# A change to a kernel

A Trainium2 kernel in Tile. Each change is traced through the code before it is run; then its result is given, and at the end why.

## The inputs

From the reference program:

~~~python
D_MODEL = 2048
BATCH = 1
SEQ = 256
DEPTH = 2
N_MIXERS = 2
N_CONV_LAYERS = (DEPTH + N_MIXERS - 1) // N_MIXERS
N_ATTN_LAYERS = DEPTH // N_MIXERS
CONV_WIDTH = 31
DIFF_HEADS = 8
DIFF_HEAD_DIM = D_MODEL // (2 * DIFF_HEADS)
DIFF_V_DIM = 2 * DIFF_HEAD_DIM
D_FF = 4 * D_MODEL
ROPE_THETA = 10000.0
Q_BLOCK = 128
DEEPNORM_ALPHA = (2.0 * DEPTH) ** 0.25
DEEPNORM_BETA = (8.0 * DEPTH) ** -0.25
LN_EPS = 1e-5
RMS_EPS = 1e-5
LAMBDA_PARAM_STD = 0.1
MAX_POS_OFFSET = 1024
kernel_name = "hybrid_conformer_conv_diff_attn_deepnorm_adaln"
~~~

The reference program's inputs, by name, type and shape:

~~~text
x: float32 [1, 256, 2048]
c: float32 [1, 2048]
positions: int32 [1, 256]
ada_w: float32 [2, 2048, 12288]
ada_b: float32 [2, 12288]
ln_mix_g: float32 [2, 2048]
ln_mix_b: float32 [2, 2048]
ln_ffn_g: float32 [2, 2048]
ln_ffn_b: float32 [2, 2048]
conv_pw1_w: float32 [1, 2048, 4096]
conv_pw1_b: float32 [1, 4096]
conv_dw_w: float32 [1, 31, 2048]
conv_dw_b: float32 [1, 2048]
conv_ln_g: float32 [1, 2048]
conv_ln_b: float32 [1, 2048]
conv_pw2_w: float32 [1, 2048, 2048]
conv_pw2_b: float32 [1, 2048]
attn_qkv_w: float32 [1, 2048, 6144]
attn_lq1: float32 [1, 128]
attn_lk1: float32 [1, 128]
attn_lq2: float32 [1, 128]
attn_lk2: float32 [1, 128]
attn_subln_g: float32 [1, 256]
attn_o_w: float32 [1, 2048, 2048]
mlp_w1: float32 [2, 2048, 8192]
mlp_b1: float32 [2, 8192]
mlp_w2: float32 [2, 8192, 2048]
mlp_b2: float32 [2, 2048]
~~~

## The kernel

This version passes the check below. Parts that the changes do not touch are left out, as marked.

~~~python
import math
from contextlib import ExitStack
import numpy as np
import concourse.bass as bass
import concourse.tile as tile
from concourse import mybir
from concourse._compat import with_exitstack
from concourse.masks import make_identity
F32 = mybir.dt.float32
F32R = mybir.dt.float32r
I32 = mybir.dt.int32
AF = mybir.ActivationFunctionType
# ... lines 13 to 15 left out
P = 128
D = 2048
S = 256
NT = S // P
KC = D // P
DFF = 4 * D
NG = 512
CW = 31
PAD = CW - 1
HD = 128
DEPTH = 2
# ... lines 27 to 33 stand in the diff
EXTRA = ({}, {}, {}, {14: "D"}, {13: "D", 15: "D"},
         {0: "P", 2: "D", 4: "P", 6: "D", 8: "P", 10: "P", 12: "D", 14: "P"})
ADA_CONV = "DPDDPDDPDDPD"
FILL = (1, 1, 2, 2)
ADA_MLP = 66
ADA_WO = 8
ADA_T2 = 16
# ... lines 41 to 47 stand in the diff
M1 = (3,17)
LATE_AT = 7
GF_USE = (2,0,1,1)
ACT_B = (0, 2)
ACT_Q = (0,2)
# ... lines 53 to 58 left out
N_RAW = 4
N_SP = 4
# ... lines 61 to 75 left out
def trunk(
    ctx: ExitStack,
    tc: tile.TileContext,
    x, c, positions, ada_w, ada_b, ln_mix_g, ln_mix_b, ln_ffn_g, ln_ffn_b,
    conv_pw1_w, conv_pw1_b, conv_dw_w, conv_dw_b, conv_ln_g, conv_ln_b,
    conv_pw2_w, conv_pw2_b, attn_qkv_w, attn_lq1, attn_lk1, attn_lq2, attn_lk2,
    attn_subln_g, attn_o_w, mlp_w1, mlp_b1, mlp_w2, mlp_b2, inv_freq, out,
):
    nc = tc.nc
    const = ctx.enter_context(tc.tile_pool(name="const", bufs=1))
    big = ctx.enter_context(tc.tile_pool(name="big", bufs=1))
    wraw = ctx.enter_context(tc.tile_pool(name="wraw", bufs=N_RAW))
    wsp = ctx.enter_context(tc.tile_pool(name="wsp", bufs=N_SP))
    work = ctx.enter_context(tc.tile_pool(name="work", bufs=2))
# ... lines 90 to 92 left out
    araw = early.enter_context(tc.tile_pool(name="araw", bufs=2))
    econv = early.enter_context(tc.tile_pool(name="econv", bufs=1))
    late = {}
    ps_mm = ctx.enter_context(tc.tile_pool(name="ps_mm", bufs=4, space=PSUM))
    ps_tp = [early.enter_context(tc.tile_pool(name="ps_tp", bufs=3, space=PSUM))]
    ps_ada = early.enter_context(tc.tile_pool(name="ps_ada", bufs=1, space=PSUM))
    def tp_tile(name):
        return ps_tp[0].tile([P, 512], F32, tag="tp", name=name)
    def mm_bank(name):
        return ps_mm.tile([P, NG], F32, tag="mm", name=name)
# ... lines 103 to 108 left out
    def inv_sqrt(dst, src, n):
        nc.gpsimd.tensor_tensor(dst, src, neg_half.broadcast_to([P, n]), op=ALU.pow)
    def load_rows(rows_list, name, queue=None):
        rt = work.tile([P, P], F32, tag="S", name=f"rows_{name}", bufs=3)
        o = 0
        for r in rows_list:
            (queue or nc.scalar).dma_start(rt[o:o + r.shape[0], :], r)
# ... lines 116 to 149 left out
    def tick(n=1):
        ticks[0] += n
        due = [f for d, f in put_off if d <= ticks[0]]
        put_off[:] = [(d, f) for d, f in put_off if d > ticks[0]]
        for f in due:
            f()
        flush()
    def flush():
        while trailing:
            trailing.pop(0)()
# ... lines 160 to 163 left out
    def ada_raw(name):
        homes = {"first": ("own", "own", ux[:, :2048], ux[:, 2048:], conv_x[:, :2048]), "own": ("own",),
                 "conv": ("own", "weights"), "pw2": ("own", ux[:, 2048:], "own", conv_x[:, :2048])}[n_raw[1]]
        home = homes[n_raw[0] % len(homes)]
# ... lines 168 to 175 left out
    def slice_tiles(i, v, f0, nf):
        n0, w = (v * KC + f0) * P, nf * P
        per = 2048 // w
# ... lines 179 to 185 left out
    def ada_slice_dve_steps(i, v, f0, nf, m, first=True):
        st = {}
        load, per, w = slice_tiles(i, v, f0, nf)
# ... lines 189 to 221 left out
    def ada_slice_steps(i, v, f0, nf, m, first=False, apart=False):
        st = {}
        load, per, w = slice_tiles(i, v, f0, nf)
# ... lines 225 to 235 left out
        def step(a):
# ... lines 237 to 239 left out
            if a == 0:
                st["ps"] = ps_ada.tile([P, NG], F32, tag="ada", name=f"aps_{i}_{v}_{f0}")[:, :w]
            for kc in range(a * per, (a + 1) * per):
                r = 32 * (kc % 4)
                nc.tensor.matmul(st["ps"][r:r + 32, :], lhsT=condr[:, kc, :], rhs=wv[:, kc % per, :],
                                 start=(kc < 4), stop=(kc >= KC - 4))
# ... lines 246 to 256 left out
    def ada_both_steps(i, f0, nf, ms):
# ... lines 258 to 261 left out
        per = 2048 // wt
        av = ada_w[i].rearrange("(kc p) n -> p kc n", p=P)
        def load(b, k=None):
            t = ada_raw(f"aw_{i}_b{k}_{f0}_{b}")
            tv = t.rearrange("p (j n) -> p j n", n=wt)
            for n, (v, _) in enumerate(ms):
                if k in (None, n):
                    n0 = (v * KC + f0) * P
# ... lines 270 to 282 left out
                st["ps"] = [t[:, :wt]] if join else [t, tp_tile(f"apsb_{i}_{f0}")]
# ... lines 284 to 312 left out
    def ada_steps(i, v, q0=0, m=None):
        st = {}
        c0, nr = q0 * NG, 32 * (4 - q0)
        def step(kc):
            w = wraw.tile([P, 2048], F32, tag="raw", name=f"adaw_{i}_{v}_{kc}")[:, c0:]
# ... lines 318 to 324 left out
            if kc == KC - 1:
                st["m"] = m or mod_tile(i, v)
                def sums():
                    ps = tp_tile(f"adps_{i}_{v}")
# ... lines 329 to 346 left out
    ada_q, items, n_items, limit = [], [], [0, 0], [5]
# ... lines 348 to 367 left out
    def load_ahead():
        while n_items[1] < len(items) and n_items[1] - n_items[0] < limit[0]:
            mode, load, _ = items[n_items[1]]
            if n_raw[1] != mode:
                n_raw[:] = [0, mode]
            load()
            n_items[1] += 1
# ... lines 375 to 377 left out
    def ada_next(n=1):
        for _ in range(n):
            if n_items[0] < n_items[1]:
                items[n_items[0]][2]()
                used(1)
# ... lines 383 to 387 left out
    def pump_ada(n):
        for _ in range(n):
            if ada_q:
                ada_q.pop(0)()
    def need(*ivs):
        assert all(iv in mods for iv in ivs), ivs
    def hT_pair(tag, name):
        hi = big.tile([P, KC, S], F32R, tag=tag + "h", name=name + "_hi")
        lo = big.tile([P, KC, S], F32R, tag=tag + "l", name=name + "_lo")
        return hi, lo
    def put_split(pair, c0, n, s0, ns, src, eng=None, trail=False):
        hi, lo = pair
        h = hi[:, c0:c0 + n, s0:s0 + ns]
        l = lo[:, c0:c0 + n, s0:s0 + ns]
        nc.scalar.copy(h, src)
        def low():
            (eng or nc.vector).tensor_tensor(l, src, h.bitcast(F32), op=ALU.subtract)
        if trail:
            trailing.append(low)
        else:
            low()
    def to_featT(src, pair, mul, add, name, c2s):
        pts = {}
        for c2 in c2s:
            pts[c2] = tp_tile(f"{name}_t{c2}")
            for j in range(2):
                cc = 2 * c2 + j
                for t in range(NT):
                    nc.tensor.transpose(out=pts[c2][:, j * S + t * P: j * S + (t + 1) * P],
                                        in_=src[:, t, cc * P:(cc + 1) * P], identity=ident)
        def rest():
            for c2, pt in pts.items():
                h32 = work.tile([P, 2, S], F32, tag="B", name=f"{name}_h{c2}")
# ... lines 421 to 428 left out
                put_split(pair, 2 * c2, 2, 0, S, h32)
        return rest
    def feat_t(src, pair, mul, add, t, name):
        def block(b):
            pt = tp_tile(f"{name}_t{t}{b}")
            h32 = work.tile([P, 4, P], F32, tag="B", name=f"{name}_h{t}{b}")
            for j in range(4):
                cc = 4 * b + j
                nc.tensor.transpose(out=pt[:, j * P:(j + 1) * P], in_=src[:, t, cc * P:(cc + 1) * P],
# ... lines 438 to 446 left out
            flush()
            put_split(pair, 4 * b, 4, t * P, P, h32, eng=nc.gpsimd if b in POOL_LO else None, trail=True)
        return [lambda b=b: block(b) for b in range(4)] + [flush]
    raws = {}
    def load_raw(src, name):
        raw = wraw.tile([P, 2048], F32, tag="raw", name=f"w_{name}")
# ... lines 453 to 461 stand in the diff
        return [rw[:, q] for q in range(2)]
    def split_raw(rq, name):
        hi = wsp.tile([P, 1024], F32R, tag="whi", name=f"wh_{name}")
# ... lines 465 to 474 stand in the diff
    def mm_parts(pss, pair, parts, kc0, first, last):
        hi, lo = pair
        for a, (wh, wl) in enumerate(parts):
            kc = kc0 + a
            for t in range(NT):
                xh = hi[:, kc, t * P:(t + 1) * P]
                xl = lo[:, kc, t * P:(t + 1) * P]
                nc.tensor.matmul(pss[t], lhsT=xh, rhs=wh, start=(kc == first), stop=False)
                nc.tensor.matmul(pss[t], lhsT=xh, rhs=wl, start=False, stop=False)
                nc.tensor.matmul(pss[t], lhsT=xl, rhs=wh, start=False, stop=(kc == last))
    jobs, halves, split = [], [], []
    def add_group(key, pair, srcs, lead=False, tail=False, pump=None, start=None, pre_t=None, on_t=None,
                  only=None, prep=None, between=None, on_pool=(), bias=None):
        blocks = [[i] for i in range(len(srcs))]
        if lead:
            blocks[:2] = [[0, 1]]
        if tail:
            blocks[-2:] = [[len(srcs) - 2, len(srcs) - 1]]
        per = srcs[0].shape[1]
        for blk in blocks:
# ... lines 495 to 519 stand in the diff
            split.append([(hv[:, a, :], lv[:, a, :]) for a in range(per)])
            if q == 1 and pump is not None:
                pump()
    def run_jobs():
        banks, h = {}, 0
        for n, job in enumerate(jobs):
            if job["start"] is not None:
                job.pop("start")()
                job["start"] = None
            pair = job["pair"]()
            key, nk = job["key"], job["nk"]
            if job["kc0"] == 0:
                banks[key] = [mm_bank(f"{key}_ps{t}") for t in range(NT)]
            pss = banks[key]
            def half(j, t):
                steps = []
                kc0 = job["kc0"] + j * len(split[h])
                for a, (wh, wl) in enumerate(split[h + j]):
                    kc = kc0 + a
                    for tt in t:
                        if job["pre_t"] is not None and kc == 0 and (tt or not job["pre_done"]):
                            for f in job["pre_t"](tt):
                                f()
                        xh = pair[0][:, kc, tt * P:(tt + 1) * P]
                        xl = pair[1][:, kc, tt * P:(tt + 1) * P]
                        if kc == 0 and job["bias"] is not None:
                            for n, (sel, row) in enumerate(job["bias"]()):
                                nc.tensor.matmul(pss[tt], lhsT=sel, rhs=row, start=(n == 0), stop=False)
                        nc.tensor.matmul(pss[tt], lhsT=xh, rhs=wh, start=(kc == 0 and job["bias"] is None),
                                         stop=False)
                        nc.tensor.matmul(pss[tt], lhsT=xh, rhs=wl, start=False, stop=False)
                        nc.tensor.matmul(pss[tt], lhsT=xl, rhs=wh, start=False, stop=(kc == nk - 1))
                        if kc == nk - 1 and job["on_t"] is not None:
                            steps.append(lambda tt=tt: job["on_t"](tt, pss[tt]))
                return steps
            if job["n"] == 2:
                for j in range(2):
                    fetch(h + j + AHEAD)
                    for f in half(j, range(NT)):
# ... lines 559 to 580 stand in the diff
                            tail, feat = [], []
                            if nxt is not None and nxt["pre_t"] is not None:
# ... lines 583 to 600 stand in the diff
        a = 2048 // width
        return [v[:, k0 + i:k0 + i + a, n0:n0 + width] for i in range(0, nk, a)]
    def ln_finish(stats, scale, name):
        mv = small.tile([P, 2], F32, tag="mv", name=f"{name}_mv")
        nc.vector.bn_aggr(mv, stats)
# ... lines 606 to 616 left out
    def normalise(src, t, mv, rs, nb, js=range(4), on_act=False):
        for j in js:
            sl = slice(j * NG, (j + 1) * NG)
            if on_act:
                nc.scalar.activation(src[:, t, sl], src[:, t, sl], AF.Identity, scale=rs, bias=nb)
            else:
                nc.vector.tensor_scalar(src[:, t, sl], src[:, t, sl], mv[:, 0:1], rs, ALU.subtract, ALU.mult)
    def gate_bcast(m, name):
        if late:
            gb = late["pool"].tile([P, D], F32, tag="gb", name=name)
# ... lines 627 to 630 left out
        rows = work.tile([P, P], F32, tag="S", name=f"{name}_r", bufs=3)[:KC, :]
# ... lines 632 to 636 left out
    def bc_row(row, name, bt=None):
        if bt is None:
            bt = work.tile([P, NG], F32, tag="bc_b2", name=name, bufs=1)
# ... lines 640 to 642 left out
    def base_x(g_row, b_row, name, first, step):
        def quarter(q):
            sl = slice(q * NG, (q + 1) * NG)
            gbr = work.tile([P, 2, NG], F32, tag="bc_gb", name=f"{name}_gb{q}", bufs=1)
            gr = bc_row(g_row[sl], f"{name}_g{q}", gbr[:, 0, :])
            if b_row is not None:
                br = bc_row(b_row[sl], f"{name}_b{q}", gbr[:, 1, :])
                nc.gpsimd.tensor_scalar(br, br, ALPHA, 0.0, ALU.mult, ALU.add)
            for t in range(NT):
                nc.gpsimd.tensor_tensor(z[:, t, sl], z[:, t, sl], gr, op=ALU.mult)
                if b_row is not None:
                    nc.gpsimd.tensor_tensor(z[:, t, sl], z[:, t, sl], br, op=ALU.add)
        for q in range(4):
            defer(first + step * q, lambda q=q: quarter(q))
    def base_bias(m, b2, b, name, step):
# ... lines 658 to 662 left out
        rows = work.tile([P, P], F32, tag="S", name=f"{name}_r", bufs=3)[:KC, :]
# ... lines 664 to 694 left out
    XW = 2 * UW - 3
# ... lines 696 to 699 left out
    pw1v = conv_pw1_w[0].rearrange("(kc p) (h n) -> p kc h n", p=P, h=2)
    cs = [{} for _ in range(8)]
    def conv_shift(j, bs=range(4)):
        u = cs[j]["u"].rearrange("p n s -> p (n s)")
        for b in bs:
            for r in range(4):
                dst, src = xs_buf[j % 2][32 * r:32 * r + 32, b, :XW], u[32 * b:32 * b + 32, r:r + XW]
# ... lines 707 to 720 left out
        cs[j]["ps", n] = ps = tp_tile(f"cv_{j}_{n}")
# ... lines 722 to 737 left out
    def conv_stats(j, n):
        ch = 2 * j + n
        for t in range(NT):
            nc.vector.bn_stats(vst[t][:, ch, :], vtok[:, t, ch * P:(ch + 1) * P])
    def glu(j):
# ... lines 743 to 745 left out
        pa = mm_bank(f"pa_{j}")
        pg = mm_bank(f"pg_{j}")
        for cc in range(2):
            for t in range(NT):
# ... lines 750 to 755 left out
        for cc in range(2):
            ch = 2 * j + cc
            sg = work.tile([P, S], F32, tag="S", name=f"sg_{j}_{cc}", bufs=3)
# ... lines 759 to 762 left out
    hT = hT_pair("hT", "h0")
    mul = small.tile([P, KC], F32, tag="hmul", name="h0_mul")
    m_sc, m_sh = mod_tile(0, SC_M), mod_tile(0, SH_M)
    acc_sb = [work.tile([P, NT, NG], F32, tag="bc_gb", name="sums_0", bufs=1)]
    acc_sb += [vtok[:, :, q * NG:(q + 1) * NG] for q in range(4)]
    acc_sb += [work.tile([P, NT, NG], F32, tag="X", name=f"sums_{g}", bufs=3) for g in range(5, NGRP)]
    for g in range(NGRP):
        cs[g]["ut"] = [acc_sb[g][:, t, :] for t in range(NT)]
# ... lines 771 to 776 left out
    def tap_columns():
# ... lines 778 to 784 left out
        for b in range(4):
            for r in range(4):
                n4 = (CW - r + 3) // 4
                dst = wcv[32 * r:32 * r + 32, :, :n4, :, b]
                src = ptv[32 * b:32 * b + 32, :, r::4, :]
                if b:
                    nc.scalar.copy(dst, src)
                else:
                    nc.vector.tensor_copy(dst, src)
        nc.vector.tensor_reduce(eye, ident.rearrange("p (r c) -> p c r", c=32), axis=AX.X, op=ALU.add)
    def other_vectors(n):
        if n == 0:
            adab.append(as_cols(small_rows["adab1"], "adab1"))
        elif n == 1:
            cv.update(lnc=as_cols(small_rows["ln"], "ln"))
        elif n == 2:
            cv.update(b1c=as_cols(small_rows["b1"], "b1"))
        else:
            cv.update(subg=as_cols(small_rows["subg"], "subg"))
            nc.vector.tensor_scalar(cv["subg"], cv["subg"], 1.0 - LAMBDA_INIT, None, ALU.mult)
    engines = mybir.EngineType
    early_pe = tc.manual_schedule(engines={engines.PE})
# ... lines 807 to 813 stand in the diff
            sc, sh = both[:1], both[1:]
            ada_step.append([([], f) for f in both[2]])
            ada_end.append((both[3],))
        else:
            sc = ada_slice_dve_steps(0, SC_M, f0, nf, m_sc)
            sh = ada_slice_steps(0, SH_M, f0, nf, m_sh, True)
            ada_step.append([(sc[1][a], sh[1][a]) for a in range(len(sc[0]))])
            ada_end.append((sc[2], sh[2]))
        pair = [[("first", sc[0][a], None), ("first", sh[0][a], None)] for a in range(len(sc[0]))]
# ... lines 823 to 845 stand in the diff
            q = n_w[1]
            w_parts.append(split_raw(raw[q], f"{name}_{q}"))
# ... lines 848 to 853 stand in the diff
        fns = later[:]
        later.clear()
        for f in fns:
            f()
    def ada_pair(s):
        rows, sh_step = ada_step[s].pop(0)
        n = len(rows) // 2
        for f in rows[:n]:
            f()
        sh_step()
        def rest():
# ... lines 865 to 870 stand in the diff
        for t in range(NT):
            nc.scalar.activation(z[:, t, sl], z[:, t, sl], AF.Copy, scale=ALPHA)
    def end_ada(s):
        for f in ada_end[s]:
            f()
    def put_h1(s):
        c0 = SLICES[s][0]
        nc.vector.tensor_scalar(mul[:, c0:c0 + 1], m_sc[:, c0:c0 + 1], 1.0, None, ALU.add)
        pt = tp_tile(f"h0_t1_{c0}")
        for t in range(NT):
            nc.tensor.transpose(out=pt[:, t * P:(t + 1) * P], in_=z[:, t, c0 * P:(c0 + 1) * P], identity=ident)
        h32 = work.tile([P, 1, S], F32, tag="B", name=f"h0_h1_{c0}")
        nc.vector.tensor_scalar(h32[:, 0, :], pt[:, :S], mul[:, c0:c0 + 1], m_sh[:, c0:c0 + 1], ALU.mult, ALU.add)
        put_split(hT, c0, 1, 0, S, h32)
    def put_h(s, c2):
        f0, nf = SLICES[s]
        if nf == 1:
            return put_h1(s)
        if 2 * c2 == f0:
            nc.vector.tensor_scalar(mul[:, f0:f0 + nf], m_sc[:, f0:f0 + nf], 1.0, None, ALU.add)
        to_featT(z, hT, mul, m_sh, "h0", [c2])()
        if c2 % 2:
            later.append(lambda: alpha_x(c2 // 2))
    def add_up(g, s, pss):
        for t in range(NT):
            if s == 0 and t == 0:
                nc.scalar.copy(cs[g]["ut"][t], pss[t])
            elif s == 0:
                nc.vector.tensor_copy(cs[g]["ut"][t], pss[t])
# ... lines 900 to 916 stand in the diff
        pending()
    end_ada(0)
    put_h(0, 0)
    for _ in range(2):
        split_half()
    gate0 = {}
    bias0 = {}
    def pw2_bias():
        rows = work.tile([P, NG], F32, tag="bc_b2", name="pw2b", bufs=1)[0:4]
        with tc.issue_after(raws["dma"].ins):
            nc.sync.dma_start(rows, conv_pw2_b[0].rearrange("(q n) -> q n", n=NG))
        hl = work.tile([P, 2, NG], F32R, tag="X", name="pw2b_hl", bufs=3)[0:4]
        nc.scalar.copy(hl[:, 0, :], rows)
        nc.vector.tensor_tensor(hl[:, 1, :], rows, hl[:, 0, :].bitcast(F32), op=ALU.subtract)
# ... lines 931 to 934 left out
    def at(n, fn, *args):
        plan.setdefault(n, []).append(lambda: fn(*args))
    for j, c in enumerate(STAGE):
        for e in range(2):
            at(c[e] + 1, conv_out, j, e)
    for j, c in enumerate(STAGE):
        for e in range(2):
            at(c[e] + 2, conv_tok, j, e)
    for j, c in enumerate(STAGE):
        at((4, 6)[j] if j < 2 else STAGE[j - 2][0], glu, j)
    at(23, lambda: nc.scalar.activation(warm, ones[:, 0:1], AF.Silu))
    for j, c in enumerate(STAGE):
        for e in range(2):
            at(c[e], conv_products, j, e)
    for j, c in enumerate(STAGE):
        for b in range(4):
            at((5, 6, 7, 8)[b] if j == 0 else (9, 10, 11, 12)[b] if j == 1 else STAGE[j - 1][b // 2], conv_shift, j, [b])
    for j, c in enumerate(STAGE):
# ... lines 953 to 959 left out
    def run_plan(n):
        for f in plan.pop(n, []):
            f()
    for s, (f0, nf) in enumerate(SLICES):
        last = f0 + nf == KC
        h = 0
# ... lines 966 to 1002 stand in the diff
                put_h(s + 1, SLICES[s + 1][0] // 2 + n)
        if s == CV_AT:
            conv_vectors()
            tap_columns()
# ... lines 1007 to 1009 left out
        if s == OV_AT + 1:
            load_small(3, "ln", [ln_mix_g[0], ln_mix_b[0], ln_ffn_g[0], ln_ffn_b[0], ln_mix_g[1], ln_mix_b[1],
                                 mlp_b2[0], mlp_b2[1]])
            load_small(0, "subg", [attn_subln_g[0]])
    pending()
    for n in range(len(ADA_CONV)):
        run_plan(16 + n)
        ada_next()
        tick()
    first_part.__exit__(None, None, None)
    def fill(n):
        for _ in range(n):
            ada_next()
            tick()
    run_plan(28)
    fill(FILL[0])
    run_plan(29)
    run_plan(30)
    fill(FILL[1])
    assert not plan
    mv = small.tile([P, NT, 2], F32, tag="cmv", name="cln_mv", bufs=1)
    rs = small.tile([P, NT], F32, tag="crs", name="cln_rs", bufs=1)
    nb = small.tile([P, NT], F32, tag="cnb", name="cln_nb", bufs=1)
    for t in range(NT):
        nc.vector.bn_aggr(mv[:, t, :], vst[t])
    nc.vector.tensor_scalar(rs, mv[:, :, 1], LN_EPS, None, ALU.add)
    inv_sqrt(rs, rs, NT)
    nc.vector.scalar_tensor_tensor(nb, mv[:, :, 0], -1.0, rs, ALU.mult, ALU.mult)
    for q in range(4):
        for t in range(NT):
            normalise(vtok, t, mv[:, t, :], rs[:, t:t + 1], nb[:, t:t + 1], [q], on_act=(t == 1 and q != 3))
    fill(FILL[2])
    tick(10)
    need((0, G_M))
    gate0["gb"] = gate_bcast(mods[(0, G_M)], "gb0")
    oT = hT_pair("hT", "swish")
    def swish(c2):
        pt = tp_tile(f"sw_{c2}")
        y = work.tile([P, 2, S], F32, tag="B", name=f"swy_{c2}")
        for j in range(2):
            cc = 2 * c2 + j
            for t in range(NT):
# ... lines 1052 to 1073 left out
    def out_proj(pair, w2d, gate, name, pump, at_end, start=None, hold=False, on_pool=((),) * 4, bias=None):
        st = stats_tile(name)
        def on_t(q):
            def fn(t, ps):
                add_gated(ps, gate["gb"], t, q, f"{name}_g{q}{t}")
# ... lines 1079 to 1082 left out
        def add(q, **kw):
            add_group(f"{name}_{q}", pair, wtiles(w2d, 0, KC, q * NG), tail=(q == 3), pump=pump,
                      start=start if q == 0 else None, on_t=on_t(q), on_pool=on_pool[q],
                      bias=bias and bias(q), **kw)
        for q in range(4):
            if not hold:
                add(q)
            elif q < 2:
# ... lines 1091 to 1097 left out
    def pump_t2():
        n_t2[0] += 1
        if n_t2[0] == 1:
            n_t2.append(len(items) - n_items[0])
        while len(items) - n_items[0] > max(0, n_t2[1] * (1 - n_t2[0] / ADA_T2)):
            ada_next()
# ... lines 1104 to 1106 left out
    def ada_between(n):
        for _ in range(n):
            if gf_use:
                gf_use.pop(0)()
                if len(gf_use) > 1:
                    gf_load[4 - len(gf_use) + 1]()
    early_ve = tc.manual_schedule(engines={mybir.EngineType.DVE})
    out_proj(lambda: oT, conv_pw2_w[0], gate0, "pw2", pump_t2, lambda st, t: ln_t(st, t, ALPHA, "lnm0"),
             start=early_ve.__enter__, on_pool=POOL_T2,
             bias=lambda q: lambda: [(bias0["one"][:, q:q + 1].broadcast_to([4, P]), bias0["hl"][:, n, :])
                                     for n in range(2)])
    def mlp(i, ln_g, ln_b, gcol, bcol, pump, at_end, start=None, mid=None):
        gate, sc, cur = {}, {}, {}
        st = stats_tile(f"mlp{i}")
        def begin():
# ... lines 1122 to 1128 stand in the diff
        def pre_t(t):
            return feat_t(z, cur["hT"], sc["mul"], sc["add"], t, f"hm{i}")
        def start_gate():
            need((i, G_F))
            gate["gb"] = gate_bcast(mods[(i, G_F)], f"gbm{i}")
            base_bias(mods[(i, G_F)], cv["lnc"][:, 96 + KC * i:96 + KC * (i + 1)], bcol, f"basem{i}", 4)
        def begin_q(q):
            if q == 0:
                begin()
            if q == 2 and mid is not None:
                mid()
            cur["uT"] = hT_pair("uT", f"u{i}_{q}")
# ... lines 1141 to 1143 left out
        for q in range(4):
            for g in range(4):
                n0 = q * D + g * NG
                def on_t1(t, ps, q=q, g=g, n0=n0):
                    us = work.tile([P, NG], F32, tag="A", name=f"us_{i}_{q}_{g}_{t}")
                    nc.scalar.copy(us, ps)
                    uT = cur["uT"]
                    def rest():
# ... lines 1152 to 1155 left out
                        r = work.tile([P, 4, P], F32, tag="B", name=f"r_{i}_{q}_{g}_{t}")
                        f0 = i * 64 + n0 // P
# ... lines 1158 to 1165 left out
                        else:
                            nc.vector.tensor_tensor(r, pt.rearrange("p (a n) -> p a n", a=4),
                                                    cv["b1c"][:, f0:f0 + 4].unsqueeze(2).broadcast_to([P, 4, P]),
                                                    op=ALU.add)
                            nc.vector.scalar_tensor_tensor(r, r, 0.0, r, ALU.max, ALU.mult)
# ... lines 1171 to 1179 stand in the diff
                    add_gated(ps, gate["gb"], t, n, f"w2g_{i}_{q}_{n}_{t}")
                    if q == 3:
                        nc.vector.bn_stats(st[t][:, n, :], z[:, t, n * NG:(n + 1) * NG])
                        if n == 3:
                            return at_end(st, t)
                add_group(f"w2_{i}_{q}_{n}", lambda: cur["uT"], wtiles(mlp_w2[i], q * KC, KC, n * NG), pump=pump,
                          start=(lambda q=q: begin_w2(q)) if n == 0 else None,
                          tail=(q == 3 and n == 3), on_t=on_t2)
    def begin_late():
        ada_next(100)
        while not all(iv in mods for iv in [(0, SC_F), (0, SH_F)]):
            tick()
        defer(LATE_AT, close_early)
    def close_early():
# ... lines 1194 to 1196 left out
        late["pool"] = ctx.enter_context(tc.tile_pool(name="late", bufs=1))
    n_ada0 = 7 * KC
    tiles_done = [0]
    def pump_slow():
# ... lines 1201 to 1208 left out
        while late and ada_q and n_ada0 - len(ada_q) < int(want + 1e-6):
            pump_ada(1)
    mlp(0, ln_mix_g[0], ln_mix_b[0], cv["lnc"][:, 0:16], cv["lnc"][:, 16:32], pump_slow,
        lambda st, t: ln_t(st, t, ALPHA, "lna"), start=begin_late, mid=lambda: attn_tables())
    at = {}
    def attn_tables():
        posi = small.tile([P, NT], I32, tag="posi", name="posi", bufs=1)
        with tc.issue_after(raws["dma"].ins):
            nc.sync.dma_start(posi, positions[0].rearrange("(t p) -> p t", p=P))
        posf = small.tile([P, NT], F32, tag="posf", name="posf", bufs=1)
# ... lines 1219 to 1221 left out
        rope = const.tile([P, 3, NT, 64], F32, tag="early1", name="rope")
        at.update(cos=rope[:, 0], sinP=rope[:, 1], sinN=rope[:, 2])
        def positions_f():
            nc.vector.tensor_copy(posf, posi)
        def angles(t, which, dst):
            ang = work.tile([P, 64], F32, tag="S", name=f"ang{t}{which}", bufs=3)
            nc.vector.tensor_scalar(ang, ivf, posf[:, t:t + 1], None, ALU.mult)
            kk = work.tile([P, 64], F32, tag="S", name=f"kk{t}_{which}", bufs=3)
            nc.vector.tensor_scalar(kk, ang, 1.0 / TWO_PI, which, ALU.mult, ALU.add)
            nc.vector.tensor_scalar(kk, kk, MAGIC, None, ALU.add)
            nc.vector.tensor_scalar(kk, kk, MAGIC, None, ALU.subtract)
            rr = work.tile([P, 64], F32, tag="S", name=f"rr{t}_{which}", bufs=3)
# ... lines 1234 to 1240 left out
        def negative():
            for t in range(NT):
                nc.vector.tensor_scalar(at["sinN"][:, t, :], at["sinP"][:, t, :], -1.0, None, ALU.mult)
        lrow = work.tile([P, 4, HD], F32, tag="bc_gb", name="lrow", bufs=1)[0:1]
        for n, v in enumerate((attn_lq1, attn_lk1, attn_lq2, attn_lk2)):
# ... lines 1246 to 1251 left out
        def lam_sums():
            lpr = work.tile([P, 2, HD], F32, tag="S", name="lpr", bufs=3)[0:1]
            nc.vector.tensor_tensor(lpr, lrow[:, 0::2, :], lrow[:, 1::2, :], op=ALU.mult)
            nc.vector.tensor_reduce(lsum, lpr, axis=AX.X, op=ALU.add)
            nc.scalar.activation(lexp, lsum, AF.Exp)
        def lam_one():
            nc.vector.tensor_tensor(lam1, lexp[:, 0:1], lexp[:, 1:2], op=ALU.subtract)
# ... lines 1259 to 1268 left out
        for t in range(NT):
            steps += [lambda t=t: angles(t, 0.0, at["sinP"]), lambda t=t: angles(t, 0.25, at["cos"])]
        steps += [negative, lam_sums, lam_one, lam_all]
        for n, f in enumerate(steps):
            defer(4 + 3 * n, f)
    sc1 = {}
# ... lines 1275 to 1281 stand in the diff
                                           ALPHA, "ha")
    def pre_attn(t):
        return feat_t(z, sc1["hT"], sc1["mul"], sc1["add"], t, "ha")
    gate1 = {}
    def start_gate1():
# ... lines 1287 to 1289 left out
    def rope_evac(nm, g, kv):
        def on_t(t, ps):
            ph = ps.rearrange("p (h d) -> p h d", h=4)
            p1 = work.tile([P, 4, P], F32, tag="A", name=f"rp1_{nm}{g}{t}")
            nc.vector.tensor_tensor(p1.rearrange("p h (b d) -> p (h b) d", b=2),
                                    ps.rearrange("p (h d) -> p h d", d=64),
                                    at["cos"][:, t, :].unsqueeze(1).broadcast_to([P, 8, 64]), op=ALU.mult)
            p2 = work.tile([P, 4, P], F32, tag="B", name=f"rp2_{nm}{g}{t}")
# ... lines 1298 to 1302 left out
            def rest():
# ... lines 1304 to 1306 left out
                if t == 0:
                    kv[nm] = work.tile([P, 4, S], F32, tag="X", name=f"{nm}T_{g}", bufs=3)
                nc.scalar.copy(kv[nm][:, :, t * P:(t + 1) * P], pt.rearrange("p (h n) -> p h n", h=4))
            defer(3, rest)
        return on_t
    def unit(g, hh, qb, kv):
# ... lines 1313 to 1315 left out
        def s1():
# ... lines 1317 to 1323 left out
            sm = work.tile([P, 2, S], F32, tag="C", name=f"{nm}_sm")
# ... lines 1325 to 1328 left out
            nc.vector.tensor_reduce(mx, sm[:, :, :kend], axis=AX.X, op=ALU.max)
# ... lines 1330 to 1335 left out
        def s1b():
# ... lines 1337 to 1340 left out
            nc.vector.scalar_tensor_tensor(sm[:, 0, :kend], sm[:, 0, :kend], rz[:, 0:1],
                                           sm[:, 1, :kend], ALU.mult, ALU.subtract)
        def s2():
# ... lines 1344 to 1348 left out
            aT = work.tile([P, S], F32, tag="R", name=f"{nm}_aT", bufs=3)
            nc.scalar.copy(aT[:, :kend], ap_[:, :kend])
            d["aT"] = aT
        def s3():
# ... lines 1353 to 1358 left out
            on = work.tile([P, 256], F32, tag="S", name=f"{nm}_on", bufs=3)
# ... lines 1360 to 1365 left out
        def s4():
            on = d["on"]
            po = tp_tile(f"{nm}_ot")
            o32 = work.tile([P, 2, P], F32, tag="bc_gb", name=f"{nm}_o32", bufs=1)
# ... lines 1370 to 1374 left out
                                        None, ALU.mult)
            put_split(sc1["oT"], (2 * g + hh) * 2, 2, qb * P, P, o32, trail=True)
        return s1, s1b, s2, s3, s4
    plan = {False: ((4, 8, 12, 16), (5, 9, 13, 17), (7, 11, 15, 19), (10, 14, 18, 22), (13, 17, 21, 25)),
            True: ((4, 6, 9, 12), (5, 7, 10, 13), (6, 9, 12, 14), (8, 11, 14, 16), (10, 13, 16, 18))}
# ... lines 1380 to 1387 stand in the diff
        def start_units(g=g, kv=kv):
            units = [unit(g, hh, qb, kv) for hh in range(2) for qb in range(NT)]
            for u, stages in enumerate(units):
                for stage, at_ticks in zip(stages, plan[g == 3]):
                    defer(at_ticks[u], stage)
        def keep_v(t, ps, g=g, kv=kv):
            if t == 0:
                kv["v"] = work.tile([P, NT, NG], F32, tag="X", name=f"vs_{g}", bufs=3)
            nc.scalar.copy(kv["v"][:, t, :], ps)
        add_group(f"qkv_v{g}", pair, wtiles(attn_qkv_w[0], 0, KC, 2 * D + g * NG), pump=pump_slow,
                  start=start_units, on_t=keep_v)
    out_proj(lambda: sc1["oT"], attn_o_w[0], gate1, "wo", pump_slow, lambda st, t: ln_t(st, t, ALPHA, "lnm1"),
             start=lambda: defer(2, start_gate1), hold=True)
    fin = {}
    def last_ln(st, t):
        if t == 0:
            fin["gb"] = big.tile([P, 2, D], F32, tag="hTh", name="fin")
            nc.sync.dma_start(fin["gb"][:, 0, :], ln_ffn_g[1].partition_broadcast(P))
            nc.sync.dma_start(fin["gb"][:, 1, :], ln_ffn_b[1].partition_broadcast(P))
# ... lines 1407 to 1409 left out
        def norm(t, qs, on_ve):
# ... lines 1411 to 1413 left out
            for q in qs:
                sl = slice(q * NG, (q + 1) * NG)
                if on_ve:
                    nc.vector.scalar_tensor_tensor(z[:, t, sl], z[:, t, sl], mv[:, 0:1], gbt[:, 0, sl],
                                                   ALU.subtract, ALU.mult)
# ... lines 1419 to 1427 left out
    mlp(1, ln_mix_g[1], ln_mix_b[1], cv["lnc"][:, 64:80], cv["lnc"][:, 80:96], pump_slow, last_ln)
    run_jobs()
    tick(20)
    early_ve.__exit__(None, None, None)
    early_pe.__exit__(None, None, None)
_INS = ['x', 'c', 'positions', 'ada_w', 'ada_b', 'ln_mix_g', 'ln_mix_b', 'ln_ffn_g', 'ln_ffn_b',
        'conv_pw1_w', 'conv_pw1_b', 'conv_dw_w', 'conv_dw_b', 'conv_ln_g', 'conv_ln_b',
        'conv_pw2_w', 'conv_pw2_b', 'attn_qkv_w', 'attn_lq1', 'attn_lk1', 'attn_lq2', 'attn_lk2',
        'attn_subln_g', 'attn_o_w', 'mlp_w1', 'mlp_b1', 'mlp_w2', 'mlp_b2']
def kernel(**inputs):
# ... lines 1438 to 1441 left out
    inputs = dict(inputs)
    inputs["inv_freq"] = (np.float32(10000.0) ** (
        -np.arange(0, HD, 2, dtype=np.float32) / np.float32(HD))).astype(np.float32)
    for name in _INS + ["inv_freq"]:
        a = np.ascontiguousarray(inputs[name])
        arrays[f"in_{name}_dram"] = a
        args.append(nc.dram_tensor(f"in_{name}_dram", a.shape, mybir.dt.from_np(a.dtype),
                                   kind="ExternalInput").ap())
    args.append(nc.dram_tensor("out_dram", (1, S, D), F32, kind="ExternalOutput").ap())
# ... lines 1451 to 1454 left out
~~~

## The check

Each version is built for the chip and then run in the instruction-level simulator with its race detector on. The run must end, and the outputs must be finite and agree with the reference within bounds. A version can fail by a data race, a semaphore race, a deadlock, NaN or inf, wrong values, a read of memory that it has not written, or a refusal by the build. The simulator fills memory that was never written with NaN and refuses most reads of bytes that still belong to an earlier tile. Tile gives a tile its slot at its first write; tiles of one tag take their slots in the order in which the code first writes them, while other ready work may be reordered; a deadlock over slots is found when the kernel is built.

## Change 1, to the kernel above

~~~diff
--- before.py
+++ after.py
@@ -27,7 +27,7 @@
 NGRP = 8
 SLICES = ((0, 1), (1, 1), (2, 2), (4, 4), (8, 4), (12, 4))
 BOTH_PE = 4
-PAIR_AT = ((4,), (2, 5), (1, 3, 5, 6), (1, 4, 7, 10), (1, 4, 7, 10), ())
+PAIR_AT = ((4,), (2, 5), (2, 4, 5, 7), (1, 4, 7, 10), (1, 4, 7, 10), ())
 END_AT = (5, 6, 7, 12, 12, None)
 X_AT = {(0, 0): (256, 512), (1, 0): (512, 1024), (3, 0): (1024, 2048)}
 STAGE = ((9, 11), (13, 15), (16, 17), (18, 19), (20, 21), (22, 23), (24, 25), (26, 27))
@@ -41,7 +41,7 @@
 AHEAD = 4
 POOL_LO = (3,)
 U_WAIT = 2
-POOL_LEAD = (1,2,3)
+POOL_LEAD = ()
 POOL_TAIL = (-1,-3)
 GF_LOAD = 16
 M2 = (196, 207)
@@ -453,9 +453,7 @@
         rv = raw.rearrange("p (a h n) -> p a h n", a=src.shape[1], h=2)
         for h in range(2):
             raws["dma"] = nc.sync.dma_start(rv[:, :, h, :], src[:, :, h, :])
-        if src.shape[1] == 4:
-            rw = raw.rearrange("p (q a n) -> p q a n", q=2, a=2)
-        elif src.shape[1] == 2:
+        if src.shape[1] == 2:
             rw = raw.rearrange("p (a h q n) -> p q a h n", a=2, h=2, q=2)
         else:
             rw = raw.rearrange("p (h q b n) -> p q b h n", h=2, q=2, b=2)
@@ -465,10 +463,7 @@
         lo = wsp.tile([P, 1024], F32R, tag="wlo", name=f"wl_{name}")
         hv = hi.rearrange("p (a n) -> p a n", n=NG)
         lv = lo.rearrange("p (a n) -> p a n", n=NG)
-        if len(rq.shape) == 4:
-            hq, lq = [v.rearrange("p a (h n) -> p a h n", h=2) for v in (hv, lv)]
-        else:
-            hq, lq = hv, lv
+        hq, lq = [v.rearrange("p a (h n) -> p a h n", h=2) for v in (hv, lv)]
         nc.scalar.copy(hq, rq)
         nc.vector.tensor_tensor(lq, rq, hq.bitcast(F32), op=ALU.subtract)
         return [(hv[:, a, :], lv[:, a, :]) for a in range(2)]
@@ -495,25 +490,37 @@
             if only is not None and blk[0] not in only:
                 continue
             first = blk[0] == 0
-            jobs.append(dict(key=key, pair=pair, n=2 * len(blk), kc0=blk[0] * per, nk=per * len(srcs),
+            jobs.append(dict(key=key, pair=pair, n=2 * len(blk), own=int(lead) if first else 0, kc0=blk[0] * per, nk=per * len(srcs),
                              start=start if first else None, pre_t=pre_t if first else None, pre_done=False, prep=prep if first else None, on_t=on_t, bias=bias if first else None,
                              between=between if first else None))
             for i in blk:
                 for q in range(2):
                     pool = ((lead and 2 * i + q in POOL_LEAD) or (tail and 2 * (i - len(srcs)) + q in POOL_TAIL)
                             or 2 * i + q in on_pool)
-                    halves.append((f"{key}_{i}", srcs[i], q, pump, nc.gpsimd if pool else nc.vector))
-    def fetch(n):
+                    home = (None, "x", "late")[2 * i + q + 1] if lead and 2 * i + q < lead else None
+                    halves.append((f"{key}_{i}", srcs[i], q, pump, nc.gpsimd if pool else nc.vector, home))
+    def fetch(n, low=None):
         while len(split) < min(n, len(halves)):
-            name, src, q, pump, eng = halves[len(split)]
+            name, src, q, pump, eng, home = halves[len(split)]
             if q == 0:
                 raws["raw"] = wraw.tile([P, 2048], F32, tag="raw", name=f"w_{name}")
                 raws["dma"] = nc.sync.dma_start(raws["raw"].rearrange("p (a n) -> p a n", a=src.shape[1]), src)
             rq = raws["raw"][:, q * 1024:(q + 1) * 1024]
-            hi = wsp.tile([P, 1024], F32R, tag="whi", name=f"wh_{name}_{q}")
-            lo = wsp.tile([P, 1024], F32R, tag="wlo", name=f"wl_{name}_{q}")
+            if home == "x":
+                hi = work.tile([P, 1024], F32R, tag="X", name=f"wh_{name}_{q}", bufs=3)
+                lo = work.tile([P, 1024], F32R, tag="X", name=f"wl_{name}_{q}", bufs=3)
+            elif home == "late":
+                hi = late["pool"].tile([P, 1024], F32R, tag="whi", name=f"wh_{name}_{q}")
+                lo = late["pool"].tile([P, 1024], F32R, tag="wlo", name=f"wl_{name}_{q}")
+            else:
+                hi = wsp.tile([P, 1024], F32R, tag="whi", name=f"wh_{name}_{q}")
+                lo = wsp.tile([P, 1024], F32R, tag="wlo", name=f"wl_{name}_{q}")
             nc.scalar.copy(hi, rq)
-            eng.tensor_tensor(lo, rq, hi.bitcast(F32), op=ALU.subtract)
+            if low is None:
+                eng.tensor_tensor(lo, rq, hi.bitcast(F32), op=ALU.subtract)
+            else:
+                low.append(lambda lo=lo, rq=rq, hi=hi, eng=eng: eng.tensor_tensor(
+                    lo, rq, hi.bitcast(F32), op=ALU.subtract))
             per = src.shape[1] // 2
             hv = hi.rearrange("p (a n) -> p a n", a=per)
             lv = lo.rearrange("p (a n) -> p a n", a=per)
@@ -559,22 +566,35 @@
                         f()
                     tick()
             else:
+                nxt = jobs[n + 1] if n + 1 < len(jobs) else None
+                own, more = job["own"], nxt["own"] if nxt is not None else 0
+                if more:
+                    change = tc.manual_schedule(engines={mybir.EngineType.Activation})
+                    change.__enter__()
                 fetch(h + 4)
                 tail = []
+                if more and nxt["prep"] is not None and nxt["prep"][0]:
+                    nxt.pop("prep")[1]()
+                    nxt["prep"] = None
                 for t in range(NT):
                     if job["between"]:
                         job["between"](GF_USE[2 * t])
                     for j in range(4):
                         if job["between"] and j == 2:
                             job["between"](GF_USE[2 * t + 1])
-                        if t == NT - 1:
-                            fetch(h + j + AHEAD)
+                        if t == NT - 1 and not more and not own:
+                            fetch(h + 4 + j)
+                        if t == NT - 1 and more and j >= 2:
+                            fetch(h + 4 + min(more + j - 1, 3))
                         steps = half(j, [t])
+                        if t == 0 and more and 1 <= j <= more:
+                            fetch(h + 4 + j)
+                        if t == NT - 1 and own:
+                            fetch(h + 4 + max(j + 1, own))
                         if steps and t == 0:
                             tail = steps[0]() or []
-                            nxt = jobs[n + 1] if n + 1 < len(jobs) else None
                             if nxt is not None and nxt["prep"] is not None:
-                                tail.append(nxt["prep"])
+                                tail.append(nxt["prep"][1])
                         elif steps:
                             for f in tail:
                                 f()
@@ -583,18 +603,25 @@
                                 nxt["start"]()
                                 nxt["start"], nxt["pre_done"] = None, True
                                 feat = nxt["pre_t"](0)
+                            low = []
                             if feat:
                                 feat.pop(0)()
+                                fetch(h + 4 + 4, low)
                             tail = steps[0]() or []
                             while tail or feat:
                                 if tail:
                                     tail.pop(0)()
+                                flush()
                                 if feat:
                                     feat.pop(0)()
+                                if low and not tail:
+                                    low.pop(0)()
                         elif t == NT - 1 and tail:
                             tail.pop(0)()
                         if j % 2:
                             tick()
+                if own:
+                    change.__exit__(None, None, None)
             h += job["n"]
     def wtiles(w2d, k0, nk, n0, width=NG):
         v = w2d.rearrange("(kc p) n -> p kc n", p=P)
@@ -807,7 +834,7 @@
     early_pe.__enter__()
     first_part = tc.manual_schedule(engines={engines.DVE, engines.Activation, engines.SP})
     first_part.__enter__()
-    ada_step, ada_end = [], []
+    ada_step, ada_end, item_end = [], [], []
     for s, (f0, nf) in enumerate(SLICES):
         if s < BOTH_PE:
             both = ada_both_steps(0, f0, nf, ((SC_M, m_sc), (SH_M, m_sh)))
@@ -823,23 +850,32 @@
         for h in range(-1, 16):
             if s == 0 and h < 0:
                 items.extend(i for p in pair for i in p)
+                pair = []
             elif s and h in PAIR_AT[s - 1]:
                 items.extend(pair.pop(0))
             if s and h in EXTRA[s - 1]:
                 add_items("first", EXTRA[s - 1][h])
+            if not pair and len(item_end) == s:
+                item_end.append(len(items))
     extra = [EXTRA[-1][h] for h in sorted(EXTRA[-1])]
     add_items("own", extra)
     add_items("conv", ADA_CONV)
     add_items("pw2", "P" * sum(FILL) + "DDDDP" * 8)
     assert not any(later_ada.values())
-    w_src = [(f"pw1_{g}_{s}", pw1v[:, f0:f0 + nf, :, g * 256:(g + 4 // nf) * 256])
-             for s, (f0, nf) in enumerate(SLICES) for g in range(0, NGRP, 4 // nf)]
-    w_raw, w_parts, n_w = [], [], [0, 0]
+    w_src = []
+    for s, (f0, nf) in enumerate(SLICES):
+        ng, nk = (4, 1) if nf == 1 else (2, 2)
+        w_src += [(f"pw1_{g}_{s}_{k}", pw1v[:, f0 + k:f0 + k + nk, :, g * 256:(g + ng) * 256], s)
+                  for g in range(0, NGRP, ng) for k in range(0, nf, nk)]
+    w_raw, w_parts, n_w, w_free = [], [], [0, 0], [N_RAW]
     def load_w():
-        if n_w[0] < len(w_src):
-            name, src = w_src[n_w[0]]
+        while w_free[0] and n_w[0] < len(w_src):
+            name, src, s = w_src[n_w[0]]
+            if s < BOTH_PE and n_items[1] < item_end[s]:
+                break
             w_raw.append((load_raw(src, name), name))
             n_w[0] += 1
+            w_free[0] -= 1
     def split_half():
         if w_raw:
             raw, name = w_raw[0]
@@ -848,6 +884,7 @@
             n_w[1] = 1 - q
             if q:
                 w_raw.pop(0)
+                w_free[0] += 1
                 load_w()
     later = []
     def pending():
@@ -865,6 +902,7 @@
             for f in rows[n:]:
                 f()
             used(2)
+            load_w()
         later.append(rest)
     def alpha_x(q):
         sl = slice(q * NG, (q + 1) * NG)
@@ -900,17 +938,11 @@
             else:
                 nc.vector.tensor_tensor(cs[g]["ut"][t], cs[g]["ut"][t], pss[t], op=ALU.add)
     xv = x[0].rearrange("(t p) d -> p t d", p=P)
-    limit[0] = 2
-    load_ahead()
-    nc.sync.dma_start(z[:, :, 0:256], xv[:, :, 0:256])
-    load_w()
-    load_w()
-    limit[0] = 4
-    load_ahead()
-    load_w()
-    load_w()
-    limit[0] = 5
-    load_ahead()
+    for limit[0] in (2, 4, 5):
+        load_ahead()
+        if limit[0] == 2:
+            nc.sync.dma_start(z[:, :, 0:256], xv[:, :, 0:256])
+        load_w()
     adab.append(as_cols(adab0_rows, "adab0"))
     while ada_step[0]:
         ada_pair(0)
@@ -966,37 +998,46 @@
         if s == 1:
             load_small(0, "conv", [conv_pw1_b[0], conv_dw_b[0], conv_ln_g[0], conv_ln_b[0]])
             nc.sync.dma_start(taps, conv_dw_w[0].rearrange("k (q c) -> (k q) c", q=4))
-        for g in range(NGRP):
-            pss = [mm_bank(f"pw1_{g}_{s}_ps{t}") for t in range(NT)]
-            for q in range(max(1, nf // 2)):
-                if (s, h) in X_AT:
-                    a, b = X_AT[s, h]
-                    nc.sync.dma_start(z[:, :, a:b], xv[:, :, a:b])
-                if nf > 1 or g % 2 == 0:
-                    split_half()
-                    parts = w_parts.pop(0)
-                mm_parts(pss, hT, parts if nf > 1 else parts[g % 2:g % 2 + 1], f0 + 2 * q, f0, f0 + nf - 1)
-                pending()
-                if h in PAIR_AT[s]:
-                    ada_pair(s + 1)
-                if not last and h >= END_AT[s]:
-                    n = h - END_AT[s] - 1
-                    if n < 0:
-                        pending()
-                        end_ada(s + 1)
-                    elif n < (SLICES[s + 1][1] + 1) // 2:
-                        put_h(s + 1, SLICES[s + 1][0] // 2 + n)
-                if last:
-                    run_plan(h)
-                    tick()
-                    if h == 9:
-                        limit[0] = 4
-                if h in EXTRA[s]:
-                    ada_next()
-                if s == len(SLICES) - 2 and h == 11:
-                    limit[0] = 2
-                h += 1
-            later.append(lambda g=g, s=s, pss=pss: add_up(g, s, pss))
+        if nf == 1:
+            units = [(g, 0) for g in range(NGRP)]
+        else:
+            units = [(g + i, k) for g in range(0, NGRP, 2) for k in range(0, nf, 2) for i in range(2)]
+        pss = {}
+        for g, k in units:
+            if k == 0:
+                pss[g] = [mm_bank(f"pw1_{g}_{s}_ps{t}") for t in range(NT)]
+            if (s, h) in X_AT:
+                a, b = X_AT[s, h]
+                nc.sync.dma_start(z[:, :, a:b], xv[:, :, a:b])
+            if nf > 1:
+                split_half()
+            if nf > 1 or g % 2 == 0:
+                parts = w_parts.pop(0)
+            mm_parts(pss[g], hT, parts if nf > 1 else parts[g % 2:g % 2 + 1], f0 + k, f0, f0 + nf - 1)
+            pending()
+            if nf == 1 and g % 2:
+                split_half()
+            if h in PAIR_AT[s]:
+                ada_pair(s + 1)
+            if not last and h >= END_AT[s]:
+                n = h - END_AT[s] - 1
+                if n < 0:
+                    pending()
+                    end_ada(s + 1)
+                elif n < (SLICES[s + 1][1] + 1) // 2:
+                    put_h(s + 1, SLICES[s + 1][0] // 2 + n)
+            if last:
+                run_plan(h)
+                tick()
+                if h == 9:
+                    limit[0] = 4
+            if h in EXTRA[s]:
+                ada_next()
+            if s == len(SLICES) - 2 and h == 11:
+                limit[0] = 2
+            h += 1
+            if k + 2 >= nf:
+                later.append(lambda g=g, s=s, ps=pss[g]: add_up(g, s, ps))
         if not last:
             pending()
             for n in range(h - END_AT[s] - 1, (SLICES[s + 1][1] + 1) // 2):
@@ -1122,7 +1163,7 @@
             if start is not None:
                 start()
             cur["hT"] = hT_pair("hT", f"hm{i}")
-            base_x(ln_g, None, f"basem{i}", 6, 4)
+            base_x(ln_g, None, f"basem{i}", 18, 4)
         def prep():
             need((i, SC_F), (i, SH_F))
             sc["mul"], sc["add"] = h_scalars(gcol, bcol, mods[(i, SC_F)], mods[(i, SH_F)], ALPHA, f"hm{i}")
@@ -1171,9 +1212,9 @@
                         put_split(uT, g * 4, 4, t * P, P, r, trail=True)
                     defer(U_WAIT, rest)
                 first = q == 0 and g == 0
-                add_group(f"w1_{i}_{q}_{g}", lambda: cur["hT"], wtiles(mlp_w1[i], 0, KC, n0), pump=pump, lead=first,
+                add_group(f"w1_{i}_{q}_{g}", lambda: cur["hT"], wtiles(mlp_w1[i], 0, KC, n0), pump=pump, lead=(i + 1) * first,
                           start=(lambda q=q: begin_q(q)) if g == 0 else None,
-                          pre_t=pre_t if first else None, on_t=on_t1, prep=prep if first else None,
+                          pre_t=pre_t if first else None, on_t=on_t1, prep=(i == 1, prep) if first else None,
                           between=ada_between if first and i == 0 else None)
             for n in range(4):
                 def on_t2(t, ps, q=q, n=n):
@@ -1275,7 +1316,7 @@
     def begin_attn():
         sc1["hT"] = hT_pair("hT", "ha")
         sc1["oT"] = hT_pair("uT", "attno")
-        base_x(ln_ffn_g[0], ln_ffn_b[0], "basea", 6, 5)
+        base_x(ln_ffn_g[0], ln_ffn_b[0], "basea", 18, 5)
     def prep_attn():
         need((1, SC_M), (1, SH_M))
         sc1["mul"], sc1["add"] = h_scalars(cv["lnc"][:, 32:48], cv["lnc"][:, 48:64], mods[(1, SC_M)], mods[(1, SH_M)],
@@ -1380,8 +1421,8 @@
     for g in range(4):
         kv = {}
         pair = lambda: sc1["hT"]
-        add_group(f"qkv_q{g}", pair, wtiles(attn_qkv_w[0], 0, KC, g * NG), pump=pump_slow, lead=(g == 0),
-                  start=begin_attn if g == 0 else None, prep=prep_attn if g == 0 else None, pre_t=pre_attn if g == 0 else None,
+        add_group(f"qkv_q{g}", pair, wtiles(attn_qkv_w[0], 0, KC, g * NG), pump=pump_slow, lead=2 * (g == 0),
+                  start=begin_attn if g == 0 else None, prep=(True, prep_attn) if g == 0 else None, pre_t=pre_attn if g == 0 else None,
                   on_t=rope_evac("q", g, kv))
         add_group(f"qkv_k{g}", pair, wtiles(attn_qkv_w[0], 0, KC, D + g * NG), pump=pump_slow,
                   on_t=rope_evac("k", g, kv))
~~~

### Trace

1. The hunks in order.
 - `PAIR_AT[2]` becomes (2, 4, 5, 7). `POOL_LEAD` becomes empty.
 - `load_raw` and `split_raw`: the four-chunk raw layout goes; `hq`, `lq` are always 4-D.
 - `add_group` and `fetch`: field `own`, a `home` per half. New tiles of tag "X" (work, 3 bufs) and "whi"/"wlo" in the late pool. The low part may be deferred through `low`.
 - `run_jobs`: ACT under `manual_schedule` across a tail job and a lead job, with new fetch points and an earlier `prep`.
 - `item_end`, `w_src`, `w_free`, `load_w`: pw1 weights become raws of 2 chunks by 2 groups, loaded under a gate.
 - Start-up: a loop over `limit[0]`.
 - The pw1 loop: `units` walks two groups interleaved over k. `pss` is a dict of banks from `ps_mm` (4 bufs), and `add_up` is queued at the last k.
 - `base_x` first tick 6 becomes 18, twice. `lead` is an integer and `prep` a tuple.

2. `PAIR_AT[2]`. Slice 2 has nf = 2, so there are 8 units, h = 0..7. At h = 7 `ada_pair(3)` queues its `rest`. Then `END_AT[2]` = 7 gives n = -1, and `pending()` runs that `rest` before `end_ada(3)`. After the loop `range(8 - 7 - 1, 2)` puts both column pairs. Closed by the order of those lines.

3. Raw layouts. With a = 2 the raw is 2 x 2 x 512, and `p (a h q n) -> p q a h n` gives n = 256, so `rq` is [P, 2, 2, 256]. With a = 1 it is 2 x 1024, seen as `h q b n`, again [P, 2, 2, 256]. Both match `hq`. For nf = 4 the sources run (g, k) = (0,0), (0,2), (2,0)..., and each q is one group of the pair. `units` runs (0,0), (1,0), (0,2), (1,2), (2,0)..., which is the same order. For nf = 1, q covers two groups and `parts[g % 2]` picks one. The indices agree.

4. `fetch` in the tail job, with halves h..h+3 in the four wsp slots. Can a new half want a slot whose matmuls come later on PE? With `more` = 1, after half 1 of t = 0, h+4 goes to "X". At t = 1, j = 2, h+5 takes the slot of h, whose two passes are issued. At j = 3, h+6 takes the slot of h+1. After half 3, h+7 takes that of h+2. With `more` = 2, h+4 goes to "X" and h+5 to the late pool, then h+6 and h+7 take the slots of h and h+1. In the lead job with `own` = 1 three wsp slots are held, so the first fetch takes the fourth and each later one follows its half. With `own` = 2, two slots are free and `max(1, 2)` fetches two. No shortage arises.

5. Can the deferred low part remain unwritten? `low` holds at most one entry. Five steps come from `feat_t` and one is popped, so the `while tail or feat` loop runs at least four times. On its last trip at the latest `tail` is empty, so `if low and not tail` fires. The matmuls that read it come in the next job. Closed by that line.

6. Tag "X" at those points. For `w1_0_0` the bias tile `pw2b_hl` and the new hi and lo make three. For `qkv_q0` hi and lo are followed by the later `kv` tiles, after the lead halves are used. The late pool exists by then, through `close_early`; `lead` = 1 for the first MLP avoids it. The late total cannot be formed.

7. `base_x` at 18, 22, 26, 30 ticks after `begin`. From there one tick ends the tail job, four the lead job, four the rest of that group, and 24 the next three groups, so w2 starts at about tick 33. z is first added to only when that group ends. The transposes of z for t = 1 come at about tick 3. The order holds as far as printed; where `start_gate` is called is left out.

8. Now the banks in the interleaved loop. `mm_bank` draws tag "mm" from `ps_mm` with `bufs=4`, and each group takes `NT` = 2 banks. Units (0,0) and (1,0) fill all four. Are groups 0 and 1 released before (2,0) writes? For nf = 4, (0,2) at h = 2 queues `add_up(0)`, which `pending()` runs at h = 3. At h = 4 unit (2,0) takes the banks of group 0, then `pending()` runs `add_up(1)`. At h = 5 unit (3,0) takes those of group 1. The groups alone fit exactly.

9. Who else draws on that tag in this loop? In the last slice `run_plan(h)` runs inside each unit, and `glu` has `pa = mm_bank(f"pa_{j}")` and `pg = mm_bank(f"pg_{j}")`. The plan puts `glu` at `(4, 6)[j] if j < 2 else STAGE[j - 2][0]`, so at h = 4, 6, 9, 13 inside the slice. Before the change, h = 9 was the second half of group 4, with group 3 already added by `pending()`. Two banks were held and `glu(2)` had the other two.

10. By hand after the change, last slice.
 - h = 4: unit (2,0) holds two banks, group 1 has just been added, and `glu(0)` takes the other two. This fits.
 - h = 6: unit (2,2) is issued. Group 2 is held until `add_up(2)`, which is queued only after `run_plan(6)`. Group 3 is held since h = 5. `glu(1)` wants two banks and none is free.
 - h = 9: units (4,0) and (5,0) have been written, four banks. `glu(2)` wants two. Group 4 ends with (4,2) at h = 10 and group 5 with (5,2) at h = 11.

11. Could reordering rescue it? `early_pe = tc.manual_schedule(engines={engines.PE})` is entered before this loop and left at the kernel's end, which pins PE to code order. At h = 9 PE must fill `pa_2` before the matmuls of (4,2), while `pa_2` waits for a bank that only (4,2) and then `add_up(4)` release. That is a cycle within PE itself. At h = 6 the cycle goes through DVE: `first_part` holds DVE and Activation in code order, and `add_up(2)` stands behind whatever `glu(1)` puts on DVE. The writes into `pa` are in omitted lines, but `pa` and `pg` are tiles for the loop `for cc in range(2): for t in range(NT):`, and GpSimd cannot reach PSUM. The Trainium skill's PSUM page gives 8 banks, and 4 + 3 + 1 are already allotted by the pools, so no spare bank exists.

12. Remaining places. `change` is entered in a tail job and left in the next lead job, nested inside `early_ve`. `prep` unpacks as a tuple at both uses. `for limit[0] in (2, 4, 5)` is legal and issues x after the first two items. The `need` asserts in `prep` of the second MLP and in `prep_attn` move slightly earlier, and their margin depends on omitted lines.

13. Ranking: the bank shortage in the last pw1 slice is met first and does not depend on timing, since PE order is fixed. `glu(1)` at h = 6 and `glu(2)` at h = 9 each want a fifth and sixth "mm" bank. The forecast is a deadlock over slots found at the build.

Verdict before the run: it deadlocks (chance of passing: 8 in 100).

### Result

The version deadlocked.

~~~text
DeadlockException: Deadlock detected!
Tile aw_0_2_8_3_1824 (needed by I-1825, InstDMACopy from kernel.py::183) is waiting for a slot of tag 'araw' of pool 'araw' (bufs=2); all of that tag's slots are held by aw_0_2_0_4_1687, aw_0_2_8_2_1757.
Tile pa_1_1800 (needed by I-1802, InstMatmult from kernel.py::778) is waiting for a slot of tag 'mm' of pool 'ps_mm' (bufs=4); all of that tag's slots are held by pw1_2_5_ps0_1715, pw1_2_5_ps1_1716, pw1_3_5_ps0_1759, pw1_3_5_ps1_1760.
If the tiles on a line above must be live at the same time, raise bufs= for their tag or give some of them another tag.
  line 1492, in kernel: with tile.TileContext(nc, schedule_with_timeline_sim=True) as tc:
~~~

## Trying a fix

Steps 8 to 11, at h = 6: `pa_1_1800` needs a "mm" bank while `pw1_2_5` and `pw1_3_5` hold all four. The araw line is likely its consequence. Finishing each group first in the last slice restores two banks for `glu`; weights then follow order 0, 2, 1, 3.

~~~diff
--- before.py
+++ after.py
@@ -1001,4 +1001,6 @@
         if nf == 1:
             units = [(g, 0) for g in range(NGRP)]
+        elif last:
+            units = [(g, k) for g in range(NGRP) for k in range(0, nf, 2)]
         else:
             units = [(g + i, k) for g in range(0, NGRP, 2) for k in range(0, nf, 2) for i in range(2)]
@@ -1013,5 +1015,5 @@
                 split_half()
             if nf > 1 or g % 2 == 0:
-                parts = w_parts.pop(0)
+                parts = w_parts.pop(int(last and h % 4 == 1))
             mm_parts(pss[g], hT, parts if nf > 1 else parts[g % 2:g % 2 + 1], f0 + k, f0, f0 + nf - 1)
             pending()
~~~

At h = 6 and 9 only one group holds banks, as in the passing version. `pop(1)` at h = 1, 5, 9, 13 takes the third split of each four, already made. Split h + 2 takes a slot whose split is already used; splits 0 to 3 are used at h = 0, 2, 1, 3, so four slots suffice. The remaining risk is a fault hidden later, in the lead jobs or the late pool's space. Chance of passing: 77 in 100.

The patched version passed the check.

The run confirms that completing a group before the next opens, in the last slice, removes the bank deadlock; the patched version was not run on a chip. It does not test the `araw` reading, a guess at left-out lines, separately. The patch cures the fault. It gives up the interleaving in slice 5 and keeps it in slices 3 and 4, the other two with nf = 4. The `pop` hunk was not tested alone.

## Why change 1 failed

A slot of tag "mm" is freed only by its evacuation, so that evacuation must not stand, in pinned order, behind work that waits for the slot. The rule comes from the message, from `bufs=4` and from the `manual_schedule` lines that pin the order. Before the change the group-by-group loop protected the same `glu` calls: each group's `add_up` ran in the `pending()` of the next group's first unit, so at most two groups held banks, and one when `glu` was called.

On a chip. The build stops while the instructions are being ordered, so no program exists and nothing reaches a chip.

The trace in hindsight. Step 10 decided it, with its h = 6 entry; steps 8 and 9, on which it builds, hold on recount. One statement in step 1 is false: "raws of 2 chunks by 2 groups". For nf = 1 the code takes `(4, 1)`, one chunk by four groups, as step 3 then treats it. Step 11's route through DVE rested on left-out lines of `glu`; the result fits it without showing it. Steps 6, 7 and 12 also left parts open. The message does not report the h = 9 shortage of step 10; in the patched version only group 4 holds pw1 banks there. The patched version keeps the fetch, deferred low part and `base_x` edits, so those doubts close as far as the check goes.

To carry over. When a loop is interleaved so that two accumulation groups stay open together, recount the PSUM slots at each step where other work, such as `glu` in the plan, draws on the same tag, and check whether the evacuation that frees a bank is issued before or after that work.
